# A change to a kernel

A Trainium2 kernel in Tile for eight cores. Each change is traced through the code before it is run; then its result is given, and at the end why.

## The inputs

From the reference program:

~~~python
D_MODEL = 1024
BATCH = 1
SEQ = 1024
DEPTH = 1
HEAD_DIM = 64
A_HEADS = 8
A_KV = 2
A_REP = A_HEADS // A_KV
A_WINDOW = 128
A_BLOCK = 128
B_HEADS = 8
B_KV = 2
B_REP = B_HEADS // B_KV
CMP_LEN = 32
CMP_STRIDE = 16
CMP_HIDDEN = 256
SEL_BLOCK = 64
SEL_TOPN = 16
SEL_Q_CHUNK = 64
B_WINDOW = 512
B_WIN_BLOCK = 128
N_BUCKETS = 32
MAX_EXACT = 16
MAX_DIST = 128
TOTAL_HEADS = A_HEADS + B_HEADS
N_GROUPS = 4
EXPERTS_PER_GROUP = 8
N_EXPERTS = N_GROUPS * EXPERTS_PER_GROUP
TOP_K_IN_GROUP = 2
EXPERT_FF = 512
MOE_BLOCK = 128
RMS_EPS = 1e-5
NEG = -1e30
FORCE = 1e9
A_QW = A_HEADS * HEAD_DIM
A_KVW = A_KV * HEAD_DIM
B_QW = B_HEADS * HEAD_DIM
B_KVW = B_KV * HEAD_DIM
IN_SIZES = (A_QW, A_KVW, A_KVW, B_QW, B_KVW, B_KVW, B_KVW, B_KVW, B_KVW, B_KVW, 3 * B_HEADS, 2 * D_MODEL)
IN_COLS = sum(IN_SIZES)
kernel_name = "hybrid_swa_sink_nsa_hier_moe"
_drawn_inputs = setup_float32
def setup_float32(seed: int = 0) -> dict:
    key = jax.random.key(0)
    keys = iter(jax.random.split(key, 24))
    nrm = lambda shape, scale: jax.random.normal(next(keys), shape, jnp.float32) * scale
    L = DEPTH
    return {
        "x": nrm((BATCH, SEQ, D_MODEL), 1.0),
        "rel_bias": nrm((N_BUCKETS, TOTAL_HEADS), 0.5),
        "norm_mix": 1.0 + nrm((L, D_MODEL), 0.1),
        "w_in": nrm((L, D_MODEL, IN_COLS), D_MODEL ** -0.5),
        "a_sinks": nrm((L, A_HEADS), 0.5),
        "cmp_pos_k": nrm((L, CMP_LEN, HEAD_DIM), 0.5),
        "cmp_w1_k": nrm((L, CMP_LEN * HEAD_DIM, CMP_HIDDEN), (CMP_LEN * HEAD_DIM) ** -0.5),
        "cmp_w2_k": nrm((L, CMP_HIDDEN, HEAD_DIM), CMP_HIDDEN ** -0.5),
        "cmp_pos_v": nrm((L, CMP_LEN, HEAD_DIM), 0.5),
        "cmp_w1_v": nrm((L, CMP_LEN * HEAD_DIM, CMP_HIDDEN), (CMP_LEN * HEAD_DIM) ** -0.5),
        "cmp_w2_v": nrm((L, CMP_HIDDEN, HEAD_DIM), CMP_HIDDEN ** -0.5),
        "w_br_a": nrm((L, A_QW, D_MODEL), A_QW ** -0.5),
        "w_br_b": nrm((L, B_QW, D_MODEL), B_QW ** -0.5),
        "w_out": nrm((L, D_MODEL, D_MODEL), D_MODEL ** -0.5),
        "norm_ffn": 1.0 + nrm((L, D_MODEL), 0.1),
        "w_group": nrm((L, D_MODEL, N_GROUPS), D_MODEL ** -0.5),
        "b_group": nrm((L, N_GROUPS), 0.01),
        "w_expert": nrm((L, D_MODEL, N_EXPERTS), D_MODEL ** -0.5),
        "b_expert": nrm((L, N_EXPERTS), 0.01),
        "w1": nrm((L, N_EXPERTS, D_MODEL, EXPERT_FF), D_MODEL ** -0.5),
        "w3": nrm((L, N_EXPERTS, D_MODEL, EXPERT_FF), D_MODEL ** -0.5),
        "w2": nrm((L, N_EXPERTS, EXPERT_FF, D_MODEL), EXPERT_FF ** -0.5),
        "norm_final": 1.0 + nrm((D_MODEL,), 0.1),
    }
def setup_float32(seed=0):
    import zlib
    import numpy as np
    out = dict(_drawn_inputs(seed))
    spreads = {}
    factors = {'a_sinks': 6.97, 'b_group': 3.968, 'b_expert': 4.384}
    for name, (base, spread) in spreads.items():
        noise = np.random.default_rng([zlib.crc32(name.encode()), seed]).standard_normal(out[name].shape)
        drawn = base * np.exp(spread * noise) if base else spread * noise
        out[name] = __import__('jax').numpy.asarray(drawn.astype(out[name].dtype))
    for name, factor in factors.items():
        out[name] = (out[name] * factor).astype(out[name].dtype)
    return out
def setup_inputs():
    return {k: jnp.asarray(v).astype(jnp.bfloat16) for k, v in setup_float32(0).items()}
~~~

## The kernel

This version passes the check below. Parts that the changes do not touch are left out, as marked.

~~~python
import math
import ml_dtypes
import numpy as np
import concourse.bass as bass
from concourse import mybir
from concourse.libnrt import PhysicalAddress, get_dma_mask_from_physical, logical_to_physical_core_id
BF = mybir.dt.bfloat16
F32 = mybir.dt.float32
I32 = mybir.dt.int32
U32 = mybir.dt.uint32
ALU = mybir.AluOpType
ACTF = mybir.ActivationFunctionType
AX = mybir.AxisListType
GROUPS = [list(range(8))]
NEG = -1e30
EPS = 1e-5
S = 1024
D = 1024
P = 128
DBG = False
CAP = 128
LOW = 104
def input_shard_spec():
    ax = ("core_a", "core_b", "hbm")
    return {
        "w1": (None, ax, None, None),
        "w3": (None, ax, None, None),
        "w2": (None, ax, None, None),
    }
def _bf(a):
    return np.ascontiguousarray(np.asarray(a, np.float32).astype(ml_dtypes.bfloat16))
def _bucket(n):
    n = np.maximum(n, 0)
    nf = np.maximum(n, 1).astype(np.float32)
    large = 16 + (np.log(nf / np.float32(16)) / np.float32(math.log(8.0)) * 16).astype(np.int32)
    large = np.minimum(large, 31)
    return np.where(n < 16, n, large)
def _constants():
# ... lines 39 to 42 left out
    n = np.arange(384) - 127
    oh = np.zeros((33, 2, 384), np.float32)
    for which, lim in ((0, 128), (1, 10**6)):
        ok = (n >= 0) & (n < lim)
        oh[_bucket(n)[ok], which, np.arange(384)[ok]] = 1.0
        oh[32, which, ~ok] = NEG
    full = np.concatenate([oh, oh[:, :, ::-1]], axis=1)
    c["dist"] = _bf(full.reshape(33, 4 * 384))
    k = np.arange(128)[:, None]
# ... lines 52 to 61 left out
    c["iota"] = np.tile(np.arange(128, dtype=np.float32), (128, 1))
    c["iotab"] = _bf(np.tile(np.arange(128), (128, 1)))
# ... lines 64 to 70 left out
def kernel(tc, ins, outs):
    nc = tc.nc
    V, A, G, T, Y = nc.vector, nc.scalar, nc.gpsimd, nc.tensor, nc.sync
# ... lines 74 to 79 left out
    def dump(name, ap):
        if DBG:
            t = nc.dram_tensor("dbg_" + name, list(ap.shape), ap.dtype)
            Y.dma_start(out=t.ap() if hasattr(t, "ap") and callable(t.ap) else t[:], in_=ap)
    def bcast_row(src_row, n):
        return src_row.partition_broadcast(P)
    from contextlib import ExitStack
    with ExitStack() as top:
# ... lines 88 to 99 left out
        E = mybir.EngineType
# ... lines 101 to 105 left out
        zt = hold.tile([P, D], BF, name="zt")
        V.memset(zt[:], 0.0)
        xts = [xp.tile([P, D], BF, name="xt", bufs=8) for _ in range(8)]
        def load_x(i):
            Y.dma_start(out=xts[i][:], in_=x[0, i * P:(i + 1) * P, :])
        ident = hold.tile([P, P], BF, name="ident")
        relh = cp.tile([33, 2], BF, name="relh")
        V.memset(relh[:], 1.0)
        distoh = cp.tile([33, 768], BF, name="distoh")
        wKV = ap_.tile([P, 8, 128], BF, name="wKV")
        wQ = ap_.tile([P, 8, 128], BF, name="wQ")
        wG = ap_.tile([P, 8, 3], BF, name="wG")
        gnorm = cp.tile([8, P], BF, name="gnorm")
        gcolf = cp.tile([P, 8], F32, name="gcolf")
        g8col = cp.tile([P, 8], F32, name="g8col")
        mhalf = hold.tile([P, 8], F32, name="mhalf")
        V.memset(mhalf[:], -0.5)
        mhalf2 = cp.tile([P, 1], F32, name="mhalf2")
        onesm = hold.tile([P, P], BF, name="onesm")
        V.memset(onesm[:], 1.0)
        wrb = hold.tile([P, 8, 40], BF, name="wrb")
        V.memset(wrb[:], 0.0)
        rb_b = hold.tile([P, 40], BF, name="rb_b")
        V.memset(rb_b[:], NEG)
        def wcols(w, c0, col, n):
            Y.dma_start(out=w[:, :, c0:c0 + n], in_=w_in[0, :, bass.ds(col, n)].rearrange("(k p) c -> p k c", p=P))
        load_x(0)
        Y.dma_start(out=ident[:], in_=cd["ident"][:, :])
        load_x(1)
        Y.dma_start(out=gnorm[:], in_=ins["norm_mix"][0, :].rearrange("(k p) -> k p", p=P))
# ... lines 136 to 143 left out
        Y.dma_start(out=distoh[:], in_=cd["dist"][:, 768:1536])
        load_x(4)
        identf = hold.tile([P, P], F32, name="identf")
        Y.dma_start(out=identf[:], in_=cd["identf"][:, :])
        for i in range(5, 8):
            load_x(i)
        br = cp.tile([2, 2, 384], BF, name="br")
        scr = nc.dram_tensor("bias_rows", [2, 384], BF)
# ... lines 152 to 155 left out
        ccol_b = cp.tile([P, 1], BF, name="ccol_b")
        sink_b = cp.tile([P, 1], BF, name="sink_b")
        Y.dma_start(out=ccol_b[:], in_=ins["rel_bias"][31, bass.ds(pid + 8, 1)].partition_broadcast(P))
        Y.dma_start(out=sink_b[:], in_=ins["a_sinks"][0, bass.ds(pid, 1)].partition_broadcast(P))
        flip = cp.tile([P, P], BF, name="flip")
        m4 = cp.tile([P, P], BF, name="m4")
        posn = cp.tile([32, 128], BF, name="posn")
        cw2k = cp.tile([P, 2, 64], BF, name="cw2k")
        cw2v = cp.tile([P, 2, 64], BF, name="cw2v")
        mc = cp.tile([P, 512], BF, name="mc")
        Y.dma_start(out=flip[:], in_=cd["flip"][:, :])
        Y.dma_start(out=m4[:], in_=cd["m4"][:, :])
        Y.dma_start(out=posn[:, 0:64], in_=ins["cmp_pos_k"][0])
        Y.dma_start(out=posn[:, 64:128], in_=ins["cmp_pos_v"][0])
        Y.dma_start(out=cw2k[:], in_=ins["cmp_w2_k"][0].rearrange("(m p) d -> p m d", p=P))
        Y.dma_start(out=cw2v[:], in_=ins["cmp_w2_v"][0].rearrange("(m p) d -> p m d", p=P))
        Y.dma_start(out=mc[:], in_=cd["mc"][:, :])
        xres = hp.tile([P, D], BF, name="xres")
        gffn = hold.tile([P, D], BF, name="gffn")
        gfull = hp.tile([P, D], BF, name="gfull")
        pair = hold.tile([P, P], F32, name="pair")
        epsf = hold.tile([P, 1], F32, name="epsf")
        gfin = hold.tile([P, 512], BF, name="gfin")
        iota = hold.tile([P, P], F32, name="iota")
        iotab = hold.tile([P, P], BF, name="iotab")
        tri = hold.tile([P, P], BF, name="tri")
        tok = hold.tile([P, 8, 4, 5], BF, name="tok")
        slotc = hold.tile([P, 2], F32, name="slotc")
        gfc = hp.tile([P, 8], BF, name="gfc")
# ... lines 185 to 199 left out
        wmg = ap_.tile([P, 8, 256], BF, name="wmg")
        dgs = ap_.tile([P, 8, P], F32, name="dgs", tag="big1")
        part0 = nc.dram_tensor("moe_part0", [S + P, 512], BF)
        part1 = nc.dram_tensor("moe_part1", [S + P, 512], BF)
        hn_all = nc.dram_tensor("hn_all", [S, D], BF)
        w1s, w3s, w2s = {}, {}, {}
        nbank = [0]
        def bank(shape, dt):
            nbank[0] += 1
            if nbank[0] % 2:
                return psT.tile(shape, dt, name="st", tag="st")
            return psO.tile(shape, dt, name="ot", tag="ot")
        pw = psS.tile([P, 1024], F32, name="sp")
        def warm(n):
            for _ in range(n):
                T.matmul(pw[:, 0:512], lhsT=zt[:, 0:P], rhs=zt[:, 0:512], start=True, stop=True)
        xT = ap_.tile([P, 8, S], BF, name="xT", tag="big0")
        ss = ap_.tile([P, 8], F32, name="ss")
        rstd = ap_.tile([P, 8], F32, name="rstd")
        hrstd = ap_.tile([P, 8], F32, name="hrstd")
        rrow = ap_.tile([P, S], F32, name="rrow")
        rps = [psS.tile([P, 1024], F32, name="sp")]
        onesf = cp.tile([P, P], F32, name="onesf")
        V.memset(onesf[:], 1.0)
        junk2 = hold.tile([P, D], BF, name="junk2")
        junk3 = gffn
        def square(i):
            A.activation(out=junk2[:], in_=xts[i][:], func=ACTF.Square, scale=1.0 / 32.0, accum_out=ss[:, i:i + 1])
        def square_v(i):
            V.scalar_tensor_tensor(out=junk3[:], in0=xts[i][:], scalar=1.0 / 1024.0, in1=xts[i][:], op0=ALU.mult, op1=ALU.mult, accum_out=ss[:, i:i + 1])
        def root(i, n):
            V.tensor_scalar(out=rstd[:, i:i + n], in0=ss[:, i:i + n], scalar1=EPS, scalar2=None, op0=ALU.add)
            G.tensor_tensor(out=rstd[:, i:i + n], in0=rstd[:, i:i + n], in1=mhalf[:, 0:n], op=ALU.pow)
        def spread(i, eng):
            dg = dgs[:, i, :]
            eng.tensor_scalar(out=dg, in0=identf[:], scalar1=rstd[:, i:i + 1], scalar2=None, op0=ALU.mult)
            T.matmul(rps[i // 4][:, i % 4 * P:(i % 4 + 1) * P], lhsT=onesf[:], rhs=dg, start=True, stop=True)
        tps = {}
        def turn(i):
            tps[i] = bank([P, 8, P], BF)
            for k in range(8):
                T.transpose(out=tps[i][:, k, :], in_=xts[i][:, k * P:(k + 1) * P], identity=ident[:])
        def keep(i, eng):
            (A.copy if eng is A else V.tensor_copy)(out=xT[:, :, i * P:(i + 1) * P], in_=tps[i][:])
        qA = ap_.tile([P, S], BF, name="qA")
        qB = ap_.tile([P, S], BF, name="qB")
        kA = ap_.tile([P, S], BF, name="kA")
        kS = ap_.tile([P, S], BF, name="kS")
        kW = ap_.tile([P, S], BF, name="kW")
        kcm = ap_.tile([64, 64], BF, name="kcm")
        vcm = ap_.tile([P, P], BF, name="vcm")
        V.memset(vcm[:], 0.0)
        vA = ap_.tile([P, 8, 64], BF, name="vA")
        vS = ap_.tile([P, 8, 64], BF, name="vS")
        vW = ap_.tile([P, 8, 64], BF, name="vW")
        gate = ap_.tile([P, 8, 3], F32, name="gate")
        kck = ap_.tile([P, S + 32], BF, name="kck")
        kcv = ap_.tile([P, S + 32], BF, name="kcv")
        pay = ap_.tile([P, 1024], BF, name="pay")
        recv = wp.tile([P, 8, 1024], BF, name="recv", tag="late")
        ccol = cp.tile([P, 1], F32, name="ccol")
        sinkc = cp.tile([P, 1], F32, name="sinkc")
        nsink = cp.tile([P, 1], F32, name="nsink")
        btile = cp.tile([P, 2, 256], BF, name="btile")
        hid = ap_.tile([P, 4, 64], BF, name="hid")
        V.memset(hid[:, :, 63:64], 0.0)
        def gain(w, c0, c1):
            G.tensor_tensor(out=w[:, :, c0:c1], in0=w[:, :, c0:c1], in1=(g8col if w is wQ else gcolf)[:].unsqueeze(2).to_broadcast([P, 8, c1 - c0]), op=ALU.mult)
        def project(h, w, pp=None, ks=range(8)):
            pp = bank([P, 512], F32) if pp is None else pp
            for k in ks:
                T.matmul(pp[:], lhsT=w[:, k, :], rhs=xT[:, k, h * 512:(h + 1) * 512], start=(k == 0), stop=(k == 7))
            return pp
        def keep_rows(dst, pp, lo, n, h):
            V.tensor_tensor(out=dst, in0=pp[lo:lo + n, :], in1=rrow[lo:lo + n, h * 512:(h + 1) * 512], op=ALU.mult)
        def project_t(h, w, m):
            pv = bank([P, 512], F32)
            for i in range(4):
                for k in range(8):
                    T.matmul(pv[:, i * m:i * m + m], lhsT=xT[:, k, (4 * h + i) * P:(4 * h + i + 1) * P], rhs=w[:, k, :], start=(k == 0), stop=(k == 7))
            return pv[:, 0:4 * m].rearrange("p (i c) -> p i c", c=m)
        def keep_t(dst, pv, h, m):
            V.tensor_tensor(out=dst, in0=pv, in1=rstd[:, 4 * h:4 * h + 4].unsqueeze(2).to_broadcast([P, 4, m]), op=ALU.mult)
# ... lines 283 to 338 left out
        Y.dma_start(out=wmg[:], in_=w_in[0, :, bass.ds(pid * 256 + 2072, 256)].rearrange("(k p) c -> p k c", p=P))
# ... lines 340 to 349 left out
        def release(dst, src):
            G.tensor_copy(out=dst, in_=src)
        cw1 = ap_.tile([P, 2, 16, 256], BF, name="cw1", tag="big1")
        release(cw1[0:1, 0, 0, 0:1], pay[0:1, 0:1])
        release(cw1[0:1, 1, 0, 0:1], pay[0:1, 0:1])
        Y.dma_start(out=cw1[:, 0], in_=ins["cmp_w1_k"][0].rearrange("(l p) h -> p l h", p=P))
        Y.dma_start(out=cw1[:, 1], in_=ins["cmp_w1_v"][0].rearrange("(l p) h -> p l h", p=P))
# ... lines 357 to 376 left out
        mgs = hp.tile([P, 8, 256], BF, name="mgs", tag="mgs")
        tg = hp.tile([P, 2048], BF, name="tg")
        def merge_gate(c):
            pg = bank([P, 512], F32)
            for ii in range(2):
                for k in range(8):
                    T.matmul(pg[:, ii * 256:(ii + 1) * 256], lhsT=xT[:, k, (2 * c + ii) * P:(2 * c + ii + 1) * P], rhs=wmg[:, k, :], start=(k == 0), stop=(k == 7))
            for ii in range(2):
                A.activation(out=mgs[:, 2 * c + ii, :], in_=pg[:, ii * 256:(ii + 1) * 256], func=ACTF.Tanh, scale=hrstd[:, 2 * c + ii:2 * c + ii + 1])
# ... lines 386 to 389 left out
        for e in range(3):
            w1s[e] = wp.tile([P, 8, 512], BF, name=f"w1_{e}")
            w3s[e] = wp.tile([P, 8, 512], BF, name=f"w3_{e}")
        def load_w(e, which, src):
            t = (w1s, w2s, w3s)[which - 1][e]
            release(t[0:1, 0, 0:1], src)
            Y.dma_start(out=t[:, :, :], in_=ins[f"w{which}"][0, e].rearrange("(k p) f -> p k f", p=P))
        def load_f(e, f, src):
            release(w2s[e][0:1, f, 0:1], src)
            Y.dma_start(out=w2s[e][:, f, :], in_=ins["w2"][0, e, f * P:(f + 1) * P, :])
# ... lines 400 to 403 left out
        def slot(kd):
            return bass.ds(grp * 4 + kd, 1)
        def turn_values(kd, v):
            pt = psT.tile([P, 8, 64], BF, name="st", tag="st")
            for i in range(8):
                T.transpose(out=pt[:, i, :], in_=recv[0:64, slot(kd), i * P:(i + 1) * P], identity=ident[0:64, 0:64])
            V.tensor_copy(out=v[:], in_=pt[:])
# ... lines 411 to 418 left out
        w2p = wp.tile([P, 2, 4, D], BF, name="w2p", tag="late")
        w2s[0], w2s[1] = w2p[:, 0], w2p[:, 1]
        osend = hp.tile([P, 8, P], BF, name="osend")
        orecv = hp.tile([P, 2, 8, 64], BF, name="orecv")
        den = ap_.tile([P, 8, 3], F32, name="den")
        neg = ap_.tile([P, 8, 3], F32, name="neg")
        denA = ap_.tile([P, 8], F32, name="denA")
        negA = ap_.tile([P, 8], F32, name="negA")
        es_a = ap_.tile([P, 8], F32, name="es_a")
        def near(sp, c, n, i, q, k, hh):
            b0 = i + 1 - n // P
            T.matmul(sp[:, c:c + n], lhsT=flip[:], rhs=btile[:, hh, 256 - n:256], start=True, stop=False)
            T.matmul(sp[:, c:c + n], lhsT=q[0:64, i * P:(i + 1) * P], rhs=k[0:64, b0 * P:b0 * P + n], start=False, stop=True)
        oA = psO.tile([P, 8, 64], F32, name="ot", tag="ot")
        def a_scores(g):
            sp = psS.tile([P, 1024], F32, name="sp")
            for ii in range(4):
                i = 4 * g + ii
                if i:
                    near(sp, ii * 256, 256, i, qA, kA, 0)
                else:
                    near(sp, 0, 128, 0, qA, kA, 0)
                    near(sp, 128, 128, 0, qA, kA, 0)
# ... lines 442 to 444 left out
            pr = pTp.tile([P, 1024], BF, name="prc", bufs=2)
            for ii in range(4):
                i = 4 * g + ii
                c0 = ii * 256 + (0 if i else 128)
                A.activation(out=pr[:, c0:ii * 256 + 256], in_=sp[:, c0:ii * 256 + 256], func=ACTF.Exp, bias=negA[:, i:i + 1], accum_out=denA[:, i:i + 1])
            return pr
        def a_turn(g, pr):
            pt = psT.tile([P, 8, P], BF, name="st", tag="st")
            lo = 0 if g else 1
            for b in range(lo, 8):
                T.transpose(out=pt[:, b, :], in_=pr[:, b * P:(b + 1) * P], identity=ident[:])
            pT = pTp.tile([P, 8, P], BF, name="pT", bufs=3)
            V.tensor_copy(out=pT[:, lo:8], in_=pt[:, lo:8])
            return pT
        def a_values(g, pT):
            for ii in range(4):
                i = 4 * g + ii
                if i:
                    T.matmul(oA[:, i, :], lhsT=pT[:, 2 * ii, :], rhs=vA[:, i - 1, :], start=True, stop=False)
                T.matmul(oA[:, i, :], lhsT=pT[:, 2 * ii + 1, :], rhs=vA[:, i, :], start=(i == 0), stop=True)
        def a_end():
            A.activation(out=es_a[:], in_=negA[:], func=ACTF.Exp, bias=sinkc[:])
            V.tensor_tensor(out=denA[:], in0=denA[:], in1=es_a[:], op=ALU.add)
            V.reciprocal(out=denA[:], in_=denA[:])
            V.tensor_tensor(out=osend[:, :, 0:64], in0=oA[:], in1=denA[:].unsqueeze(2).to_broadcast([P, 8, 64]), op=ALU.mult)
        xh = ap_.tile([P, 4, 63], F32, name="xh")
        x2 = ap_.tile([P, 4, 63], F32, name="x2")
        bcol = ap_.tile([P, 4], F32, name="bcol")
        phs = {}
        def compress(kv):
            t = kcv if kv else kck
            ph = phs[kv] = psT.tile([P, 2, 65], F32, name="st", tag="st")
            for m in range(2):
                for l in range(16):
                    T.matmul(ph[:, m, :], lhsT=cw1[:, kv, l, m * 128:(m + 1) * 128], rhs=t[:, 2 * l:2 * l + 1025:16],
                             start=(l == 0), stop=(l == 15), skip_group_check=True)
            c = slice(2 * kv, 2 * kv + 2)
            V.tensor_copy(out=bcol[:, c], in_=ph[:, :, 64])
            V.tensor_tensor(out=xh[:, c, :], in0=ph[:, :, 0:63], in1=bcol[:, c].unsqueeze(2).to_broadcast([P, 2, 63]), op=ALU.add)
        def gelu2():
            V.tensor_tensor(out=x2[:], in0=xh[:], in1=xh[:], op=ALU.mult)
            V.tensor_scalar(out=x2[:], in0=x2[:], scalar1=0.044715, scalar2=1.0, op0=ALU.mult, op1=ALU.add)
            V.tensor_tensor(out=x2[:], in0=x2[:], in1=xh[:], op=ALU.mult)
            A.activation(out=x2[:], in_=x2[:], func=ACTF.Tanh, scale=math.sqrt(2.0 / math.pi))
        def gelu2_end():
            V.scalar_tensor_tensor(out=hid[:, :, 0:63], in0=x2[:], scalar=1.0, in1=xh[:], op0=ALU.add, op1=ALU.mult)
            pk = psT.tile([P, 512], F32, name="st", tag="st")
            for m in range(2):
                T.matmul(pk[0:64, 0:64], lhsT=cw2k[:, m, :], rhs=hid[:, m, :], start=(m == 0), stop=(m == 1))
            for m in range(2):
                T.matmul(pk[0:64, 64:128], lhsT=hid[:, 2 + m, :], rhs=cw2v[:, m, :], start=(m == 0), stop=(m == 1))
            V.tensor_scalar(out=kcm[:], in0=pk[0:64, 0:64], scalar1=0.5, scalar2=None, op0=ALU.mult)
            for half in range(2):
                A.activation(out=vcm[half * 64:half * 64 + 64, half * 64:half * 64 + 64], in_=pk[0:64, 64:128], func=ACTF.Copy, scale=0.5)
        pcT = ap_.tile([P, 4, P], BF, name="pcT")
        sc = ap_.tile([P, 8, 64], F32, name="sc")
        pcs = ap_.tile([P, 8, 64], BF, name="pcs")
        def compressed_scores():
            sp = psS.tile([P, 1024], F32, name="sp")
            T.matmul(sp[:, 0:512], lhsT=ident[:], rhs=mc[:], start=True, stop=False, skip_group_check=True)
            for i in range(8):
                T.matmul(sp[:, i * 64:(i + 1) * 64], lhsT=qB[0:64, i * P:(i + 1) * P], rhs=kcm[:], start=False, stop=(i == 7), skip_group_check=True)
            s3 = sp[:, 0:512].rearrange("p (i n) -> p i n", n=64)
            V.tensor_reduce(out=neg[:, :, 0], in_=s3, axis=AX.X, op=ALU.max, negate=True)
            V.tensor_scalar(out=neg[:, :, 0], in0=neg[:, :, 0], scalar1=1e20, scalar2=None, op0=ALU.min)
            V.tensor_tensor(out=sc[:], in0=s3, in1=neg[:, :, 0:1].to_broadcast([P, 8, 64]), op=ALU.add)
            A.activation(out=pcs[:], in_=sc[:], func=ACTF.Exp)
        def compressed_turn():
            V.tensor_reduce(out=den[:, :, 0], in_=pcs[:], axis=AX.X, op=ALU.add)
            V.tensor_scalar(out=den[:, :, 0], in0=den[:, :, 0], scalar1=1e-30, scalar2=None, op0=ALU.max)
            pt = psT.tile([P, 4, P], BF, name="st", tag="st")
            for c in range(4):
                T.transpose(out=pt[:, c, :], in_=pcs[:, 2 * c:2 * c + 2, :].rearrange("p i n -> p (i n)"), identity=ident[:])
            A.copy(out=pcT[:], in_=pt[:])
        def score_mm(i, k, wb, edge):
            jlo = max(0, i - wb)
            sp = psS.tile([P, 1024], F32, name="sp")
            n = 256 if i >= 1 else 128
            b0 = max(0, i - 1)
            qi = slice(i * P, (i + 1) * P)
# ... lines 525 to 527 left out
            while j < i - 1:
                take = min(i - 1 - j, 2 if col == 256 else 4)
                ed = edge and j == i - 4
                T.matmul(sp[:, col:col + take * P], lhsT=qB[0:96, qi], rhs=k[0:96, j * P:(j + take) * P], start=True, stop=not ed)
# ... lines 532 to 537 left out
        def score_exp(i, spc, bi):
            sp, col, blocks = spc
            ng = neg[:, i, bi:bi + 1]
            V.tensor_reduce(out=ng, in_=sp[:, 0:col], axis=AX.X, op=ALU.max, negate=True)
            pr = pTp.tile([P, 1024 if bi == 1 else 640], BF, name="prc" if bi == 1 else "pr", bufs=2)
            A.activation(out=pr[:, 0:col], in_=sp[:, 0:col], func=ACTF.Exp, bias=ng, accum_out=den[:, i, bi:bi + 1])
            return pr, blocks
        def turn_probs(pr, blocks):
            pt = psT.tile([P, 8, P], BF, name="st", tag="st")
            for b in range(len(blocks)):
                T.transpose(out=pt[:, b, :], in_=pr[:, b * P:(b + 1) * P], identity=ident[:])
            return pt
        def keep_probs(pt, blocks, eng):
            pT = pTp.tile([P, 8, P], BF, name="pT", bufs=3)
            (A.copy if eng is A else V.tensor_copy)(out=pT[:, 0:len(blocks)], in_=pt[:, 0:len(blocks)])
            return pT
        def values(o, pT, blocks, v):
            for n, j in enumerate(blocks):
                T.matmul(o, lhsT=pT[:, n, :], rhs=v[:, j, :], start=(n == 0), stop=(n == len(blocks) - 1))
        obs = {}
        def b_mid(pi):
            T.matmul(obs[pi][:, :, 0, :], lhsT=pcT[:, pi, :], rhs=vcm[:].rearrange("p (a d) -> p a d", a=2), start=True, stop=True)
        def b_end(pi):
            i = 2 * pi
            r = ap_.tile([P, 2, 3], F32, name="rg", bufs=2)
            V.reciprocal(out=r[:], in_=den[:, i:i + 2, :])
            V.tensor_tensor(out=r[:], in0=r[:], in1=gate[:, i:i + 2, :], op=ALU.mult)
            ac = ap_.tile([P, 2, 3, 64], F32, name="ac", bufs=2)
            V.tensor_tensor(out=ac[:], in0=obs[pi][:], in1=r[:].unsqueeze(3).to_broadcast([P, 2, 3, 64]), op=ALU.mult)
            eng = V if pi == 3 else G
            eng.tensor_tensor(out=ac[:, :, 0, :], in0=ac[:, :, 0, :], in1=ac[:, :, 1, :], op=ALU.add)
            eng.tensor_tensor(out=osend[:, i:i + 2, 64:128], in0=ac[:, :, 0, :], in1=ac[:, :, 2, :], op=ALU.add)
# ... lines 570 to 578 left out
        gelu2()
        load_w(0, 1, xh[0:1, 0, 0:1])
        a_values(0, p0)
        p1 = a_turn(1, p1)
        merge_gate(3)
        a_values(1, p1)
        wbr = ap_.tile([P, 8, D], BF, name="wbr", tag="big0")
        wout = ap_.tile([P, 8, D], BF, name="wout", tag="big1")
        steps = [lambda s_: load_w(0, 3, s_), lambda s_: load_m(wbr, 0, "w_br_a", 0, s_), lambda s_: load_m(wbr, 4, "w_br_b", 0, s_),
                 lambda s_: load_m(wout, 0, "w_out", 0, s_), lambda s_: load_m(wout, 4, "w_out", 512, s_),
                 lambda s_: load_w(1, 1, s_), lambda s_: load_w(1, 3, s_), lambda s_: None]
        def load_m(t, k0, nm, r0, src):
            release(t[0:1, k0, 0:1], src)
            Y.dma_start(out=t[:, k0:k0 + 4, :], in_=ins[nm][0, r0:r0 + 512].rearrange("(k p) c -> p k c", p=P))
        def idle(dst, n):
            dst = dst.rearrange("p a b c -> p (a b c)")
            for _ in range(n):
                T.matmul(dst, lhsT=zt[:, 0:P], rhs=zt[:, 0:dst.shape[1]], start=True, stop=True)
        ps_ = pw_ = late = None
        for i in range(10):
# ... lines 599 to 621 left out
            if 0 < i < 9:
                tW = turn_probs(*pw_)
                kW_ = keep_probs(tW, pw_[1], A if i in (4, 5, 6, 7) else V)
                late = (i - 1, kW_, pw_[1])
            if i < 8:
# ... lines 627 to 633 left out
            if 0 < i < 9:
                pi = (i - 1) // 2
                if i % 2:
                    obs[pi] = psO.tile([P, 2, 3, 64], F32, name="ot", tag="ot")
# ... lines 638 to 655 left out
        pw = psT.tile([P, 512], F32, name="st", tag="st")
        for _ in range(11):
            T.matmul(pw[:], lhsT=ident[:], rhs=osend[:, 0:4, :].rearrange("p a b -> p (a b)"), start=True, stop=True)
        for which, e in ((1, 2), (3, 2)):
            load_w(e, which, orecv[0:1, 0, 0, 0:1])
        load_w(0, 2, orecv[0:1, 0, 0, 0:1])
        oT = hp.tile([P, 2, 4, P], BF, name="oT")
        for ab in range(2):
            pt = bank([P, 4, P], BF)
            for c in range(4):
                T.transpose(out=pt[:, c, :], in_=orecv[:, ab, 2 * c:2 * c + 2, :].rearrange("p r f -> p (r f)"), identity=ident[:])
            (A.copy if ab else V.tensor_copy)(out=oT[:, ab], in_=pt[:])
        merT = hp.tile([P, 8, P], BF, name="merT")
        yab = [psS.tile([P, 2, 512], F32, name="sp") for _ in range(2)]
# ... lines 670 to 674 left out
        wr = hold.tile([P, 8, 40], F32, name="wr")
        rbias = hold.tile([P, 40], F32, name="rbias")
        G.tensor_tensor(out=wr[:], in0=wrb[:], in1=gfc[:].unsqueeze(2).to_broadcast([P, 8, 40]), op=ALU.mult)
        G.tensor_copy(out=rbias[:], in_=rb_b[:])
        wall = hold.tile([P, 8, 2, 32], F32, name="wall")
        xch = top.enter_context(ExitStack())
        cc = xch.enter_context(tc.collective(replica_groups=GROUPS, shared_outs=[hn_all[:, :], wall[:]], sems=3, stream="hn"))
        cc.wait_entry_barrier(synchronizes=[wall[:]])
        for c in range(2):
            gab = hp.tile([P, 2, 512], BF, name="gab", bufs=2)
            for ab in range(2):
                V.scalar_tensor_tensor(out=gab[:, ab, :], in0=tg[:, ab * 1024 + c * 512:ab * 1024 + (c + 1) * 512], scalar=1.0, in1=yab[c][:, ab, :], op0=ALU.add, op1=ALU.mult)
            pt = bank([P, 4, P], F32)
            for k in range(4):
                for ab in range(2):
                    T.matmul(pt[:, k, :], lhsT=gab[:, ab, k * P:(k + 1) * P], rhs=ident[:], start=(ab == 0), stop=(ab == 1))
            A.copy(out=merT[:, c * 4:c * 4 + 4, :], in_=pt[:])
        hres = hold.tile([P, D], F32, name="hres")
        hg = hp.tile([P, D], F32, name="hg", tag="tg")
        st2 = hold.tile([P, 8], F32, name="st2")
        hnT = hp.tile([P, 8, P], F32, name="hnT", tag="mgs")
        hnb = hold.tile([P, D], BF, name="hnb")
        lg = hold.tile([P, 40], F32, name="lg")
        mos = []
        for c in range(2):
            cs = slice(c * 512, (c + 1) * 512)
            mo = bank([P, 512], F32)
            for k in range(8):
                T.matmul(mo[:], lhsT=merT[:, k, :], rhs=wout[:, k, cs], start=(k == 0), stop=(k == 7))
            mos.append(mo)
        halves = [slice(0, 512), slice(512, 1024)]
        def residual(c):
            V.scalar_tensor_tensor(out=hres[:, halves[c]], in0=mos[c][:], scalar=0.5, in1=xres[:, halves[c]], op0=ALU.mult, op1=ALU.add)
            A.activation(out=junk2[:, halves[c]], in_=hres[:, halves[c]], func=ACTF.Square, scale=1.0 / 32.0, accum_out=st2[:, c:c + 1])
        def turn_hidden(c, engs):
            for h, eng in enumerate(engs):
                pt = bank([P, 2, P], F32)
                for k in range(2):
                    kk = 4 * c + 2 * h + k
                    T.transpose(out=pt[:, k, :], in_=hres[:, kk * P:(kk + 1) * P], identity=identf[:])
                (A.copy if eng is A else V.tensor_copy)(out=hnT[:, 4 * c + 2 * h:4 * c + 2 * h + 2, :], in_=pt[:])
        def with_gain(c):
            V.tensor_tensor(out=hg[:, halves[c]], in0=hres[:, halves[c]], in1=gffn[:, halves[c]], op=ALU.mult)
        residual(0)
        with_gain(0)
        turn_hidden(0, (A, A))
        residual(1)
        turn_hidden(1, (V, A))
        V.scalar_tensor_tensor(out=st2[:, 2:3], in0=st2[:, 0:1], scalar=EPS, in1=st2[:, 1:2], op0=ALU.add, op1=ALU.add)
        G.tensor_tensor(out=st2[:, 2:3], in0=st2[:, 2:3], in1=mhalf[:, 0:1], op=ALU.pow)
        with_gain(1)
        V.tensor_scalar(out=hnb[:, 0:512], in0=hg[:, 0:512], scalar1=st2[:, 2:3], scalar2=None, op0=ALU.mult)
        A.activation(out=hnb[:, 512:1024], in_=hg[:, 512:1024], func=ACTF.Copy, scale=st2[:, 2:3])
        hparts = [slice(0, 512), slice(512, 1024)]
        def send_rows(c):
            return cc.remote_dma_broadcast_einops(hn_all[:, hparts[c]], hnb[:, hparts[c]], remote_sem=cc.sems[c], repeat="R p f -> S (R p) f")
        hinc = [send_rows(0)]
        pl = bank([P, 512], F32)
        for k in range(8):
            T.matmul(pl[:, 0:40], lhsT=hnT[:, k, :], rhs=wr[:, k, :], start=(k == 0), stop=(k == 7))
        V.scalar_tensor_tensor(out=lg[:], in0=pl[:, 0:40], scalar=st2[:, 2:3], in1=rbias[:], op0=ALU.mult, op1=ALU.add)
        es1.close()
        mp = top.enter_context(tc.sbuf_pool(name="moe", bufs=1, reuse_waits="tile"))
        ps = top.enter_context(tc.psum_pool(name="ps_m", bufs=1))
        hfold = mp.tile([P, 2, 2, 256], F32, name="hfold")
        fin = mp.tile([P, 2, 8, 512], BF, name="fin")
        finz = fin[:].rearrange("p a b c -> p (a b c)")
        def clear(i):
            A.copy(out=finz[:, i * 1024:(i + 1) * 1024], in_=zt[:])
        for e in range(2, 4):
            w2s[e] = mp.tile([P, 4, D], BF, name=f"w2_{e}")
        w1s[3] = mp.tile([P, 8, 512], BF, name="w1_3")
        w3s[3] = mp.tile([P, 8, 512], BF, name="w3_3")
        g8 = mp.tile([P, 8], F32, name="g8")
        gi8 = mp.tile([P, 8], U32, name="gi8")
        gif = mp.tile([P, 1], F32, name="gif")
        rs = mp.tile([P, 8], F32, name="rs")
        ge = mp.tile([P, 4], F32, name="ge")
        V.max(out=g8[:], in_=lg[:, 0:8])
        V.max_index(out=gi8[:], in_max=g8[:], in_values=lg[:, 0:8])
        V.tensor_copy(out=gif[:], in_=gi8[:, 0:1])
        V.tensor_scalar(out=rs[:, 0:1], in0=g8[:, 0:1], scalar1=-1.0, scalar2=None, op0=ALU.mult)
        A.activation(out=ge[:], in_=lg[:, 0:4], func=ACTF.Exp, bias=rs[:, 0:1], accum_out=rs[:, 1:2])
        gm = mp.tile([P, 4], F32, name="gm")
        V.tensor_scalar(out=gm[:], in0=iota[:, 0:4], scalar1=gif[:], scalar2=NEG, op0=ALU.not_equal, op1=ALU.mult)
        em = mp.tile([P, 32], F32, name="em")
        V.tensor_tensor(out=em[:].rearrange("p (g e) -> p g e", e=8), in0=lg[:, 8:40].rearrange("p (g e) -> p g e", e=8),
                        in1=gm[:].unsqueeze(2).to_broadcast([P, 4, 8]), op=ALU.add)
        e8 = mp.tile([P, 8], F32, name="e8")
        ei8 = mp.tile([P, 8], U32, name="ei8")
        eif = mp.tile([P, 2], F32, name="eif")
        V.max(out=e8[:], in_=em[:])
        V.max_index(out=ei8[:], in_max=e8[:], in_values=em[:])
        V.tensor_copy(out=eif[:], in_=ei8[:, 0:2])
        V.tensor_tensor(out=rs[:, 2:3], in0=e8[:, 1:2], in1=e8[:, 0:1], op=ALU.subtract)
        A.activation(out=rs[:, 3:4], in_=rs[:, 2:3], func=ACTF.Exp)
        wmine = mp.tile([P, 2, 32], F32, name="wmine")
        w2nd = mp.tile([P, 2, 32], F32, name="w2nd")
        w1st = mp.tile([P, 32], F32, name="w1st")
        V.tensor_scalar(out=w1st[:], in0=iota[:, 0:32], scalar1=eif[:, 0:1], scalar2=None, op0=ALU.is_equal)
        V.tensor_scalar(out=w2nd[:, 1, :], in0=iota[:, 0:32], scalar1=eif[:, 1:2], scalar2=None, op0=ALU.is_equal)
        V.scalar_tensor_tensor(out=rs[:, 4:5], in0=rs[:, 3:4], scalar=1.0, in1=rs[:, 1:2], op0=ALU.add, op1=ALU.mult)
        V.tensor_tensor(out=wmine[:, 1, :], in0=w1st[:], in1=w2nd[:, 1, :], op=ALU.add)
        V.reciprocal(out=rs[:, 5:6], in_=rs[:, 4:5])
        V.tensor_scalar(out=w2nd[:, 0, :], in0=w2nd[:, 1, :], scalar1=rs[:, 3:4], scalar2=None, op0=ALU.mult)
        V.tensor_tensor(out=w2nd[:, 0, :], in0=w2nd[:, 0, :], in1=w1st[:], op=ALU.add)
        V.tensor_scalar(out=wmine[:, 0, :], in0=w2nd[:, 0, :], scalar1=rs[:, 5:6], scalar2=None, op0=ALU.mult)
        for i in range(3):
            clear(i)
        dump("wmine", wmine[:].rearrange("p a b -> p (a b)"))
        inc = cc.remote_dma_broadcast_einops(wall[:], wmine[:], remote_sem=cc.sems[2], repeat="R p a f -> S p R a f")
        hinc.append(send_rows(1))
        for f in range(3):
            load_f(1, f, wmine[0:1, 0, 0:1])
        cc.wait_inc(cc.sems[2], inc, acquire=[wall[:]])
        for c in range(2):
            cc.wait_inc(cc.sems[c], hinc[c], acquire=[hn_all[:, hparts[c]]])
        xch.close()
        mkb = mp.tile([P, 8, 4], BF, name="mkb")
        mkn = mp.tile([P, 8, 4], F32, name="mkn")
        own = bass.ds(pid * 4, 4)
        V.tensor_copy(out=mkb[:], in_=wall[:, :, 1, own])
        pc = ps.tile([P, 512], F32, name="pb", bufs=2)
        T.matmul(pc[:, 0:32], lhsT=tri[:], rhs=mkb[:].rearrange("p t e -> p (t e)"), start=True, stop=False, skip_group_check=True)
        for t in range(7):
            T.matmul(pc[:, 4 * t + 4:32].rearrange("p (t e) -> p t e", e=4), lhsT=onesm[:],
                     rhs=mkb[:, t:t + 1, :].to_broadcast([P, 7 - t, 4]), start=False, stop=(t == 6), skip_group_check=True)
        V.tensor_scalar(out=mkn[:], in0=wall[:, :, 1, own], scalar1=1.0, scalar2=1e6, op0=ALU.subtract, op1=ALU.mult)
        G.tensor_copy(out=tok[:, :, :, 3], in_=wall[:, :, 0, own])
        G.tensor_tensor(out=tok[:, :, :, 4], in0=wall[:, :, 0, own], in1=tok[:, :, :, 3], op=ALU.subtract)
        pos = mp.tile([P, 8, 4], F32, name="pos")
        posb = mp.tile([P, 8, 4], BF, name="posb")
        pcs_ = mp.tile([P, 8, 4], F32, name="pcs_")
        V.tensor_tensor(out=posb[:].rearrange("p t e -> p (t e)"), in0=pc[:, 0:32], in1=mkn[:].rearrange("p t e -> p (t e)"), op=ALU.add)
        A.copy(out=pcs_[:].rearrange("p t e -> p (t e)"), in_=pc[:, 0:32])
        mka = mp.tile([P, 8, 32], BF, name="mka")
        A.copy(out=mka[:], in_=wall[:, :, 1, :])
        for i in range(3, 8):
            clear(i)
        G.tensor_tensor(out=pos[:], in0=pcs_[:], in1=mkn[:], op=ALU.add)
        parts = (part0, part1)
        nri = mp.tile([P, 1], I32, name="nri")
        xgs = [mp.tile([CAP, D], BF, name=f"xg{e}") for e in range(4)]
        ixs = [mp.tile([CAP, 5], F32, name=f"ix{e}") for e in range(4)]
        gis = [mp.tile([CAP, 1], I32, name=f"gi{e}") for e in range(4)]
        sis = [mp.tile([CAP, 1], I32, name=f"si{e}") for e in range(4)]
        wss = [mp.tile([CAP, 1], F32, name=f"ws{e}") for e in range(4)]
        xgTs = [mp.tile([P, 8, CAP], BF, name=f"xgT{c}") for c in range(2)]
        def turn_rows(e, n):
            xgT = xgTs[e % 2]
            for h in range(2):
                pt = ps.tile([P, 4, P], BF, name="pb", bufs=2)
                for k in range(4):
                    T.transpose(out=pt[:, k, 0:n], in_=xgs[e][0:n, (4 * h + k) * P:(4 * h + k + 1) * P], identity=ident[0:n, 0:n])
                (A.copy if h else V.tensor_copy)(out=xgT[:, 4 * h:4 * h + 4, 0:n], in_=pt[:, :, 0:n])
        def spin(k):
            pz = ps.tile([P, 512], F32, name="p1", bufs=1)
            for _ in range(k):
                T.matmul(pz[:, 0:128], lhsT=zt[:, 0:P], rhs=zt[:, 0:128], start=True, stop=True)
        def dispatch(first=False):
            if not first:
                V.tensor_scalar(out=pos[:], in0=pos[:], scalar1=float(CAP), scalar2=None, op0=ALU.subtract)
                V.tensor_copy(out=posb[:], in_=pos[:])
            ohs = {}
            def one_hot(e, h):
                if not h:
                    ohs[e] = mp.tile([P, 8, CAP], BF, name="oh", bufs=3)
                ts = slice(4 * h, 4 * h + 4)
                V.tensor_tensor(out=ohs[e][:, ts], in0=iotab[:, 0:CAP].unsqueeze(1).to_broadcast([P, 4, CAP]), in1=posb[:, ts, e:e + 1].to_broadcast([P, 4, CAP]), op=ALU.is_equal)
            def fetch(e):
                pi = ps.tile([P, 512], F32, name="py", bufs=2) if e == 3 else ps.tile([P, 512], F32, name="pb", bufs=2)
                for t in range(8):
                    T.matmul(pi[0:CAP, 0:5], lhsT=ohs[e][:, t, :], rhs=tok[:, t, e, :], start=(t == 0), stop=(t == 7))
                ix, gi = ixs[e], gis[e]
                V.tensor_copy(out=ix[:], in_=pi[0:CAP, 0:5])
                V.tensor_tensor(out=gi[:], in0=ix[:, 0:1], in1=ix[:, 1:2], op=ALU.add)
                G.indirect_dma_start(out=xgs[e][:], out_offset=None, in_=hn_all[:, :], in_offset=bass.IndirectOffsetOnAxis(ap=gi[:], axis=0))
            one_hot(0, 0)
            if first:
                spin(10)
            one_hot(0, 1)
            for e in range(3):
                if e < 2:
                    one_hot(e + 1, 0)
                fetch(e)
                if first:
                    if e == 0:
                        load_f(1, 3, gis[e][0:1, 0:1])
                    load_f(2, e, gis[e][0:1, 0:1])
                    if e == 2:
                        load_f(2, 3, gis[e][0:1, 0:1])
                if first and e == 0:
                    pn = ps.tile([P, 512], F32, name="py", bufs=2)
                    for t in range(8):
                        T.matmul(pn[:, 0:32], lhsT=onesm[:], rhs=mka[:, t, :], start=(t == 0), stop=(t == 7))
                if first:
                    spin((12, 14, 7)[e])
                if e < 2:
                    one_hot(e + 1, 1)
                if first and e == 0:
                    cmax = mp.tile([P, 1], F32, name="cmax")
                    V.tensor_reduce(out=cmax[:], in_=pn[:, 0:32], axis=AX.X, op=ALU.max)
                if first and e == 1:
                    V.tensor_copy(out=nri[:], in_=cmax[:])
            turn_rows(0, CAP)
            if first:
                load_w(3, 1, gis[2][0:1, 0:1])
                load_w(3, 3, gis[2][0:1, 0:1])
                load_w(3, 2, gis[2][0:1, 0:1])
                for h in range(2):
                    for b in range(2):
                        Y.dma_start(out=hfold[64 * b:64 * b + 64, h], in_=hres[64 * h:64 * h + 64, :].rearrange("p (a b d) -> p b a d", a=2, b=2)[:, b])
            def last():
                one_hot(3, 0)
                one_hot(3, 1)
                fetch(3)
            return last
        def mlp(n, last):
            hTs = {}
            def second(e):
                for c in range(2):
                    y = mp.tile([CAP, 512], BF, name="y", bufs=8)
                    for q in ((slice(0, 256), slice(256, 512)) if e == 3 else (slice(0, 512),)):
                        py = ps.tile([P, 512], F32, name="pb" if e == 3 and q.start else "py", bufs=2)
                        for f in range(4):
                            T.matmul(py[0:n, q], lhsT=hTs[e][f], rhs=w2s[e][:, f, c * 512 + q.start:c * 512 + q.stop], start=(f == 0), stop=(f == 3))
                        if q.start if e == 3 else c:
                            V.tensor_scalar(out=y[0:n, q], in0=py[0:n, q], scalar1=wss[e][0:n], scalar2=None, op0=ALU.mult)
                        else:
                            A.activation(out=y[0:n, q], in_=py[0:n, q], func=ACTF.Copy, scale=wss[e][0:n])
                    G.indirect_dma_start(out=parts[c][:, :], out_offset=bass.IndirectOffsetOnAxis(ap=sis[e][0:n], axis=0), in_=y[0:n], in_offset=None,
                                         compute_op=ALU.add)
            def first_layer(w, pp, e, fs=range(4)):
                for f in fs:
                    for k in range(8):
                        T.matmul(pp[:, f * n:(f + 1) * n], lhsT=w[:, k, f * P:(f + 1) * P], rhs=xgTs[e % 2][:, k, 0:n],
                                 start=(k == 0), stop=(k == 7))
            def slots(e):
                sf = mp.tile([CAP, 1], F32, name="sf", bufs=4)
                si, ws = sis[e], wss[e]
                V.scalar_tensor_tensor(out=sf[:], in0=ixs[e][:, 2:3], scalar=slotc[0:CAP, 1:2], in1=gis[e][:], op0=ALU.mult, op1=ALU.add)
                V.tensor_scalar(out=si[:], in0=sf[:], scalar1=slotc[0:CAP, 0:1], scalar2=None, op0=ALU.add)
                V.tensor_tensor(out=ws[:], in0=ixs[e][:, 3:4], in1=ixs[e][:, 4:5], op=ALU.add)
            for e in range(3):
                slots(e)
            for e in range(4):
                p1 = ps.tile([P, 512], F32, name="p1", bufs=1)
                first_layer(w1s[e], p1, e)
                if e == 0:
                    last()
                    slots(3)
                th = mp.tile([P, 4 * CAP], F32, name="th", bufs=2)
                A.activation(out=th[:, 0:4 * n], in_=p1[:, 0:4 * n], func=ACTF.Tanh, scale=0.5)
                V.scalar_tensor_tensor(out=th[:, 0:4 * n], in0=th[:, 0:4 * n], scalar=1.0, in1=p1[:, 0:4 * n], op0=ALU.add, op1=ALU.mult)
                if e:
                    second(e - 1)
                if e < 3:
                    turn_rows(e + 1, n)
                hTs[e] = []
                for fs in ((range(0, 2), range(2, 4)) if e == 3 else (range(4),)):
                    p3 = ps.tile([P, 512], F32, name="p1" if fs.start else "p3", bufs=1)
                    first_layer(w3s[e], p3, e, fs)
                    hT = mp.tile([P, 4 * CAP], BF, name="hT", bufs=3)
                    cols = slice(fs.start * n, fs.stop * n)
                    V.scalar_tensor_tensor(out=hT[:, cols], in0=th[:, cols], scalar=0.5, in1=p3[:, cols], op0=ALU.mult, op1=ALU.mult)
                    hTs[e] += [hT[:, f * n:(f + 1) * n] for f in fs]
            second(3)
        last = dispatch(True)
        cnt = nc.values_load(nri[0:1, 0:1], min_val=0, max_val=1024)
        with tc.If(cnt <= LOW) as fits:
            mlp(LOW, last)
        with fits.Else():
            with tc.If(cnt <= CAP) as fits2:
                mlp(CAP, last)
            with fits2.Else():
                mlp(CAP, last)
                with tc.For_i(CAP, cnt, CAP):
                    mlp(CAP, dispatch())
        pes = [[ps.tile([P, 512], F32, name=nm, bufs=2) for _ in range(2)] for nm in ("pe", "py")]
        for h in range(2):
            for c in range(2):
                T.matmul(pes[h][c][:, 0:256], lhsT=identf[:], rhs=hfold[:, h, c, :], start=True, stop=False)
        warm = ps.tile([P, 512], F32, name="p1", bufs=1)
        for _ in range(5):
            T.matmul(warm[:], lhsT=zt[:, 0:P], rhs=zt[:, 0:512], start=True, stop=True)
        every = mp.tile([P, 2, 2, 8, 256], BF, name="every")
        with tc.collective(replica_groups=GROUPS, shared_outs=[every[:]], sems=4, stream="rs") as cc:
            for h in range(2):
                for a in range(2):
                    dst = every[:, h, a]
                    src = parts[a][0:S, :].rearrange("(s h p) (b d) -> h s b p d", h=2, p=64, b=2)[h]
                    inc = cc.remote_dma_broadcast_einops(dst, src, remote_sem=cc.sems[2 * h + a], rearrange="R S b p d -> S (b p) R d")
                    cc.wait_inc(cc.sems[2 * h + a], inc, acquire=[dst])
        hg2 = mp.tile([P, 2, 256], F32, name="hg2")
        ob = [mp.tile([P, 512], BF, name=f"ob{h}") for h in range(2)]
        sqs = [mp.tile([P, 4], F32, name=f"sq{h}") for h in range(2)]
        pms = [ps.tile([P, 512], F32, name="pb", bufs=2) for _ in range(2)]
        A.activation(out=sqs[0][:, 3:4], in_=epsf[:], func=ACTF.Sqrt)
        def add_up(h, c):
            for r in range(8):
                T.matmul(pes[h][c][:, 0:256], lhsT=ident[:], rhs=every[:, h, c, r, :], start=False, stop=(r == 7))
            A.activation(out=junk2[:, (2 * h + c) * 256:(2 * h + c) * 256 + 256], in_=pes[h][c][:, 0:256], func=ACTF.Square, scale=1.0 / 32.0, accum_out=sqs[h][:, c:c + 1])
            if not c:
                V.tensor_tensor(out=hg2[:, h, :], in0=pes[h][0][:, 0:256], in1=gfin[:, 0:256], op=ALU.mult)
        def norm(h):
            sq = sqs[h]
            for c in range(2):
                T.matmul(pms[h][:, 0:1], lhsT=pair[:], rhs=sq[:, c:c + 1], start=(c == 0), stop=(c == 1))
            A.activation(out=sq[:, 2:3], in_=pms[h][:, 0:1], func=ACTF.Sqrt, bias=epsf[:])
            V.reciprocal(out=sq[:, 3:4], in_=sq[:, 2:3])
            A.activation(out=ob[h][:, 0:256], in_=hg2[:, h, :], func=ACTF.Copy, scale=sq[:, 3:4])
            V.scalar_tensor_tensor(out=ob[h][:, 256:512], in0=pes[h][1][:, 0:256], scalar=sq[:, 3:4], in1=gfin[:, 256:512], op0=ALU.mult, op1=ALU.mult)
        add_up(0, 0)
        add_up(0, 1)
        norm(0)
        add_up(1, 0)
        add_up(1, 1)
        norm(1)
        with tc.collective(replica_groups=GROUPS, shared_outs=[fin[:]], sems=2, stream="fin") as cc:
            for arm in tc.SwitchCoreId([E.Pool], n=128):
                first = arm.logical - arm.logical % 8
                phys = [logical_to_physical_core_id(first + r, arm.node_id_4) for r in range(8)]
                me = arm.logical % 8
                if me:
                    pa = PhysicalAddress.from_phys(phys[0], node_id=arm.node_id_4)
                    for c in range(2):
                        cc.remote_dma(fin[:, c, me, :], ob[c][:], remote_sem=cc.sems[c], pid=pa.pnc, routing_id=pa.rid,
                                      dma_engine_mask=get_dma_mask_from_physical(phys[me], phys[0]))
                else:
                    got = sum(bin(get_dma_mask_from_physical(phys[r], phys[0])).count("1") for r in range(1, 8))
                    cc.wait_entry_barrier(synchronizes=[fin[:]])
# ... lines 1006 to 1008 left out
        def store(q, h, b, t, src):
            q.dma_start(out=ov[h, b][:, t], in_=src[b * 64:b * 64 + 64].rearrange("p t (a d) -> p t a d", a=2))
        for h in range(2):
            for b in range(2):
                store((G if b else A) if h else Y, h, b, slice(0, 1), ob[h][:].unsqueeze(1))
        for h in range(2):
            for a in range(2):
                for b in range(2):
                    (A if b else Y).dma_start(out=ov[h, b][:, 1:8, a], in_=fin[b * 64:b * 64 + 64, h, 1:8, a * 256:a * 256 + 256])
~~~

## The check

Each version is built for the chip and then run in the instruction-level simulator with its race detector on. The run must end, and the outputs must be finite and agree with the reference within bounds. A version can fail by a data race, a semaphore race, a deadlock, NaN or inf, wrong values, a read of memory that it has not written, or a refusal by the build. The simulator fills memory that was never written with NaN and refuses most reads of bytes that still belong to an earlier tile. Tile gives a tile its slot at its first write; tiles of one tag take their slots in the order in which the code first writes them, while other ready work may be reordered; a deadlock over slots is found when the kernel is built.

## Change 1, to the kernel above

~~~diff
--- before.py
+++ after.py
@@ -784,7 +784,7 @@
         dump("wmine", wmine[:].rearrange("p a b -> p (a b)"))
         inc = cc.remote_dma_broadcast_einops(wall[:], wmine[:], remote_sem=cc.sems[2], repeat="R p a f -> S p R a f")
         hinc.append(send_rows(1))
-        for f in range(3):
+        for f in range(2):
             load_f(1, f, wmine[0:1, 0, 0:1])
         cc.wait_inc(cc.sems[2], inc, acquire=[wall[:]])
         for c in range(2):
@@ -854,11 +854,11 @@
                 spin(10)
             one_hot(0, 1)
             for e in range(3):
-                if e < 2:
-                    one_hot(e + 1, 0)
+                one_hot(e + 1, 0)
                 fetch(e)
                 if first:
                     if e == 0:
+                        load_f(1, 2, gis[e][0:1, 0:1])
                         load_f(1, 3, gis[e][0:1, 0:1])
                     load_f(2, e, gis[e][0:1, 0:1])
                     if e == 2:
@@ -869,25 +869,22 @@
                         T.matmul(pn[:, 0:32], lhsT=onesm[:], rhs=mka[:, t, :], start=(t == 0), stop=(t == 7))
                 if first:
                     spin((12, 14, 7)[e])
-                if e < 2:
-                    one_hot(e + 1, 1)
+                one_hot(e + 1, 1)
                 if first and e == 0:
                     cmax = mp.tile([P, 1], F32, name="cmax")
                     V.tensor_reduce(out=cmax[:], in_=pn[:, 0:32], axis=AX.X, op=ALU.max)
                 if first and e == 1:
                     V.tensor_copy(out=nri[:], in_=cmax[:])
             turn_rows(0, CAP)
-            if first:
-                load_w(3, 1, gis[2][0:1, 0:1])
-                load_w(3, 3, gis[2][0:1, 0:1])
-                load_w(3, 2, gis[2][0:1, 0:1])
-                for h in range(2):
-                    for b in range(2):
-                        Y.dma_start(out=hfold[64 * b:64 * b + 64, h], in_=hres[64 * h:64 * h + 64, :].rearrange("p (a b d) -> p b a d", a=2, b=2)[:, b])
             def last():
-                one_hot(3, 0)
-                one_hot(3, 1)
                 fetch(3)
+                if first:
+                    load_w(3, 1, gis[3][0:1, 0:1])
+                    load_w(3, 3, gis[3][0:1, 0:1])
+                    load_w(3, 2, gis[3][0:1, 0:1])
+                    for h in range(2):
+                        for b in range(2):
+                            Y.dma_start(out=hfold[64 * b:64 * b + 64, h], in_=hres[64 * h:64 * h + 64, :].rearrange("p (a b d) -> p b a d", a=2, b=2)[:, b])
             return last
         def mlp(n, last):
             hTs = {}
~~~

### Trace

1. The hunks, in order.
   - The `load_f(1, f, ...)` loop before `cc.wait_inc(cc.sems[2], ...)` shrinks from f = 0..2 to f = 0..1. Buffer: `w2s[1]`, half of `w2p`.
   - In `dispatch`, `one_hot(e + 1, 0)` loses its guard, so trip e = 2 makes `ohs[3]` (tag "oh", bufs=3). `load_f(1, 2, ...)` is added after `fetch(0)`.
   - `one_hot(e + 1, 1)` loses its guard as well.
   - The loads of `w1s[3]`, `w3s[3]`, `w2s[3]` and the four `hfold` DMAs move from the end of `dispatch` into `last()`, under `if first:`, with source `gis[3]`. `last()` loses its two one-hots.

2. `w2s[1][:, 2, :]`: is it written before `second(1)` reads it? Trip e = 0 with `first` true runs `fetch(0)`, which writes `gis[0]` through `V.tensor_tensor(out=gi[:], ...)`. Then `load_f(1, 2, gis[0][0:1, 0:1])` does a one-element Pool copy and a DMA of rows 256 to 383. Parts 0 and 1 come from the earlier loop, part 3 from the next line. All four are issued before `mlp`, where `second(1)` runs at e = 2. The Pool copy casts int32 to bf16 in SBUF, and the DMA overwrites it; the write-after-write pair goes to the same tile and Tile orders it. Closed.

3. The "oh" slots by hand. First writes in code order are `ohs[0]`, `ohs[1]` (e = 0), `ohs[2]` (e = 1), `ohs[3]` (e = 2). The fourth takes the slot of `ohs[0]`, whose readers are the eight matmuls of `fetch(0)`, issued two trips earlier and needing nothing from `ohs[3]`. Vector waits for TensorE there, and no wait runs back. The order stays 0, 1, 2, 3, as before.

4. Indices of the new one-hot: `posb[:, ts, e:e + 1]` with e = 3 fits `posb` of [P, 8, 4]. Half 0 writes t = 0..3, half 1 writes t = 4..7, so all of `ohs[3]` is written before `fetch(3)` reads t = 0..7. The old position, inside `last()`, used the same `posb`, since it changes only at the start of a later `dispatch()`. Values agree.

5. `ohs[3]` now lives across `tc.If(cnt <= LOW)`. Could it starve the loop `tc.For_i(CAP, cnt, CAP)`? Suppose its slot stayed held until the end of the conditional. Two slots remain for the loop body. Trip e = 0 needs `ohs[0]` and `ohs[1]` together; at e = 1, `ohs[2]` follows `fetch(0)`; at e = 2, `ohs[3]` follows `fetch(1)`. Two live tiles are enough at each point, because each new tile's predecessor but one has already been read. No cycle appears even under that harsh assumption.

6. The moved loads sit inside the arms. Which arms run them? `last` from `dispatch(True)` carries `first` true and is passed to `mlp(LOW, last)`, `mlp(CAP, last)` and the third `mlp(CAP, last)`. Exactly one of the three runs. The loop passes `dispatch()`, whose `first` is false, so there only `fetch(3)` runs; its weights were loaded by the third arm before the loop. Every path writes `w1s[3]`, `w3s[3]`, `w2s[3]` and `hfold` once.

7. Order within an arm: at e = 0, after `first_layer(w1s[0], p1, 0)`, `last()` runs `fetch(3)`, where Vector writes `gis[3]`; then `release(w1s[3][0:1, 0, 0:1], gis[3][0:1, 0:1])` reads it. The first reader of `w1s[3]` is `first_layer(w1s[e], p1, e)` at e = 3, and of `w2s[3]` is `second(3)`. Writer precedes reader in program order and Tile supplies the semaphores. `gis[3]` is never read before this write.

8. `hfold` is read after the conditional by `T.matmul(pes[h][c][:, 0:256], lhsT=identf[:], rhs=hfold[:, h, c, :], ...)`. Is the whole tile covered? For h and b in 0..1, rows 64b to 64b+63 with both a halves and 256 columns are written: 4 DMAs of 64 x 2 x 256, which is all of [128, 2, 2, 256]. The source `hres` is in `hold`, written by `residual` and not rewritten. The reader depends on writes in whichever arm ran; that is tracked through the conditional by Tile, which generates all semaphores.

9. Sync DMAs inside `tc.If`: the former arms held Pool DMAs but no Sync instruction. `nc.values_load(nri[0:1, 0:1], ...)` names no engine subset, so the printed line restricts no engine from having `cnt`. The Sync queue is free to wait for `cnt`: `nri` comes from Vector through `cmax`, `pn` and `mka`, and none of these waits for the moved loads. No cycle.

10. First writes inside an arm: the "moe" pool uses `reuse_waits="tile"` over space freed by `es1.close()`. Might arm two write `w1s[3]` over bytes still in use by older tiles, if the reuse wait were attached only to arm one? Older users of that space include attention tiles and `hg`. The last printed readers there, such as the logits matmuls on `hnT` and the `hnb` scaling from `hg`, feed the routing or the remote rows. `gis[3]` depends on `lg`, the exchange of `wall` and the count, so most are finished by data. `th`, `y`, `xgs[3]` and `gis[3]` are likewise first written in an arm from this pool. Which old tiles lie below `w1_3` cannot be formed, since the pool openings are left out; the printed lines show no failure.

11. Pool queue in `last()`: the indirect gather, then three one-element copies. The copies wait for `gis[3]`, already needed by the gather. `slots(3)` follows on Vector and waits for nothing on Pool. PSUM tags are untouched: `fetch(3)` still takes "py", as before, and spins still use "p1". No new tile is added, so space does not grow.

12. Weighing: slots, coverage and values close. The riskiest new access is the `hfold` read after the conditional, with its first write now inside an arm; step 8's full coverage in every arm and Tile's own semaphores close it. Residual doubt lies in how the builder tracks Sync DMAs across arms. The forecast is a pass.

Verdict before the run: it passes the check (chance of passing: 77 in 100).

### Result

The version deadlocked.

~~~text
concourse.bass_interp.DeadlockException: Deadlock detected!
Tile oh_3032 (needed by I-3018, BassTileLoopBlock from kernel.py::948) is waiting for a slot of tag 'oh' (without tag= or offset=, a tile's tag is its name) of pool 'moe' (bufs=3); only 1 of that tag's slots is held (by oh_1596), but this control-flow block can't start until as many are free as its body uses.
If the tiles on a line above must be live at the same time, raise bufs= for their tag or give some of them another tag.
Core 0 deadlocked waiting for tile slot oh_3032 (space=SB, bytes=262144, tag=Some("oh_moe_1393")) in instruction I-3018
~~~

## Trying a fix

The message names the body of `tc.For_i(CAP, cnt, CAP)`, waiting for tag "oh". `oh_1596` is `ohs[3]` of `dispatch(True)`. The new `one_hot(e + 1, 0)` at e = 2 writes it before the conditional, while `fetch(3)` reads it inside the arms, so it stays held until the whole conditional ends. The loop lies inside that conditional. Its body makes four "oh" tiles and thus uses all three slots, but only two are free. Step 5 allowed for a held slot, yet counted the body tile by tile instead of at its entry. Raising bufs to 4 could leave the same shortage, since four tiles would use four slots. The held tile needs a tag that the loop never uses; two "oh" slots plus this one keep the old space.

~~~diff
--- before.py
+++ after.py
@@ -839,5 +839,8 @@
             def one_hot(e, h):
                 if not h:
-                    ohs[e] = mp.tile([P, 8, CAP], BF, name="oh", bufs=3)
+                    if first and e == 3:
+                        ohs[e] = mp.tile([P, 8, CAP], BF, name="oh3", bufs=1)
+                    else:
+                        ohs[e] = mp.tile([P, 8, CAP], BF, name="oh", bufs=2)
                 ts = slice(4 * h, 4 * h + 4)
                 V.tensor_tensor(out=ohs[e][:, ts], in0=iotab[:, 0:CAP].unsqueeze(1).to_broadcast([P, 4, CAP]), in1=posb[:, ts, e:e + 1].to_broadcast([P, 4, CAP]), op=ALU.is_equal)
~~~

At loop entry `ohs[0]` to `ohs[2]` of the first dispatch are read and released, so both "oh" slots are free; "oh3" is used by no loop body. Two slots suffice inside `dispatch`: `ohs[2]` follows `fetch(0)` and `ohs[3]` follows `fetch(1)`. The total stays three buffers of 2 KiB per partition. The remaining risk is a hidden fault in `w1s[3]` or `hfold`, first written inside an arm; `xgs[3]` already behaves so, which favours a pass. Chance of passing: 77 in 100.

The patched version passed the check.

The run confirms that the build no longer deadlocks over "oh" and that the moved loads pass in the arm that the run took; it does not prove the slot count by itself, and nothing was run on a chip. The patch cures the fault and keeps every hunk of change 1. By slots, `ohs[2]` now waits for `fetch(0)` to read `ohs[0]`, and in the loop `ohs[3]` waits for `fetch(1)`, where three slots asked only for `fetch(0)`. No other printed place needs mending.

## Why change 1 failed

The rule comes from the message: a control-flow block that, like this loop, uses none of the tiles already holding a tag's slots can start only when as many slots of that tag are free as its whole body uses, whatever is live at one moment. In the kernel before change 1, `one_hot(3, 0)` wrote the first `ohs[3]` inside each arm and `fetch(3)` read it there, so no slot of the tag was held across the conditional.

On a chip. The build stops while the instructions are being ordered, so no program exists and nothing reaches a chip.

The trace in hindsight. Step 5 went wrong, although it reached the right place. It supposed that the slot "stayed held until the end of the conditional" and then concluded "Two live tiles are enough at each point". That counts slots as in straight-line code, and takes for granted that the loop may start and take further slots as readers finish.

The printed code gave every number: `bufs=3` on the "oh" tile, `one_hot` for e = 0 to 3 in `dispatch()`, the loop inside the last `Else`, and `fetch(3)` in a function called from all three arms.

Step 3 is sound for straight-line code but did not carry the live `ohs[3]` into the conditional. The word "slots" in step 12's "slots, coverage and values close" rests on step 5 and falls with it. The risk that step 12 names, the `hfold` read, played no part in the failure, and the patched version passes with it.

To carry over. When a change moves a tile's first write ahead of a conditional while its reader stays in the arms, count that slot as held at every nested block that, like this loop, does not use the tile, and compare the free slots of the tag with all that the block's body uses, not with what is live at one moment.
